# A change to a kernel

A Trainium2 kernel in raw Bass. Each change is traced through the code before it is run; then its result is given, and at the end why.

## The inputs

From the reference program:

~~~python
D_MODEL = 1024
BATCH = 1
SEQ = 1024
DEPTH = 1
CHUNK = 64
Q_BLOCK = 128
EPS = 1e-6
CONV_CH = D_MODEL
CONV_WIDTH = 31
MLA_HEADS = 8
QK_NOPE = 128
QK_ROPE = 64
V_DIM = 128
Q_LORA = D_MODEL // 4
KV_LORA = D_MODEL // 4
ROPE_THETA = 10000.0
PEER_HEADS = 8
PEER_KEYS = 128
PEER_EXPERTS = PEER_KEYS * PEER_KEYS
PEER_QDIM = 256
PEER_TOPK = 16
TOKEN_BLOCK = 128
IN_SIZES = (CONV_CH, CONV_CH, Q_LORA, KV_LORA, QK_ROPE, D_MODEL, D_MODEL)
IN_COLS = sum(IN_SIZES)
IN_SPLITS = [int(i) for i in np.cumsum(IN_SIZES)[:-1]]
kernel_name = "hybrid_conformer_mla_peer_block"
_drawn_inputs = setup_inputs
def setup_inputs(seed: int = 0) -> dict:
    key = jax.random.key(seed)
    ks = jax.random.split(key, 24)
    def nrm(k, shape, scale):
        return jax.random.normal(k, shape, dtype=jnp.float32) * scale
    def gain(k, shape):
        return 1.0 + nrm(k, shape, 0.02)
    L = DEPTH
    return {
        "x": nrm(ks[0], (BATCH, SEQ, D_MODEL), 1.0),
        "norm_mix_g": gain(ks[1], (L, D_MODEL)),
        "w_in": nrm(ks[2], (L, D_MODEL, IN_COLS), D_MODEL ** -0.5),
        "b_gate": nrm(ks[3], (L, 2, D_MODEL), 0.02),
        "conv_dw": nrm(ks[4], (L, CONV_WIDTH, CONV_CH), CONV_WIDTH ** -0.5),
        "conv_dw_b": nrm(ks[5], (L, CONV_CH), 0.02),
        "conv_ln_g": gain(ks[6], (L, CONV_CH)),
        "conv_ln_b": nrm(ks[7], (L, CONV_CH), 0.02),
        "conv_w_pw": nrm(ks[8], (L, CONV_CH, D_MODEL), CONV_CH ** -0.5),
        "q_norm_g": gain(ks[9], (L, Q_LORA)),
        "w_q_up": nrm(ks[10], (L, Q_LORA, MLA_HEADS * (QK_NOPE + QK_ROPE)), Q_LORA ** -0.5),
        "kv_norm_g": gain(ks[11], (L, KV_LORA)),
        "w_kv_up": nrm(ks[12], (L, KV_LORA, MLA_HEADS * (QK_NOPE + V_DIM)), KV_LORA ** -0.5),
        "mla_w_o": nrm(ks[13], (L, MLA_HEADS * V_DIM, D_MODEL), (MLA_HEADS * V_DIM) ** -0.5),
        "w_out": nrm(ks[14], (L, D_MODEL, D_MODEL), D_MODEL ** -0.5),
        "norm_ffn_g": gain(ks[15], (L, D_MODEL)),
        "peer_w_q": nrm(ks[16], (L, D_MODEL, PEER_HEADS * PEER_QDIM), D_MODEL ** -0.5),
        "peer_sub_keys": nrm(ks[17], (L, PEER_HEADS, 2, PEER_KEYS, PEER_QDIM // 2), (PEER_QDIM // 2) ** -0.5),
        "peer_u": nrm(ks[18], (L, PEER_EXPERTS, D_MODEL), D_MODEL ** -0.5),
        "peer_v": nrm(ks[19], (L, PEER_EXPERTS, D_MODEL), D_MODEL ** -0.5),
        "norm_final_g": gain(ks[20], (D_MODEL,)),
    }
def setup_inputs(seed=0):
    import zlib
    import numpy as np
    out = dict(_drawn_inputs(seed))
    spreads = {}
    factors = {'norm_mix_g': 6.937,
     'b_gate': 8.0,
     'conv_dw_b': 4.627,
     'conv_ln_g': 7.296,
     'conv_ln_b': 8.0,
     'q_norm_g': 8.0,
     'kv_norm_g': 8.0,
     'norm_ffn_g': 8.0,
     'peer_w_q': 3.954,
     'peer_sub_keys': 3.959,
     'peer_u': 4.358,
     'peer_v': 3.944,
     'norm_final_g': 2.951}
    for name, (base, spread) in spreads.items():
        noise = np.random.default_rng([zlib.crc32(name.encode()), seed]).standard_normal(out[name].shape)
        drawn = base * np.exp(spread * noise) if base else spread * noise
        out[name] = __import__('jax').numpy.asarray(drawn.astype(out[name].dtype))
    for name, factor in factors.items():
        out[name] = (out[name] * factor).astype(out[name].dtype)
    return out
~~~

## The kernel

This version passes the check below. Parts that the changes do not touch are left out, as marked.

~~~python
import math
import numpy as np
P = 128
D = 1024
T = 1024
KC = D // P
HALF = 512
TAPS = 31
HEADS = 8
NOPE, ROPE, VDIM = 128, 64, 128
LORA = 256
LC = LORA // P
# ... lines 13 to 39 left out
J_ROUTER = J_NORM_H + 1
R_JOBS = 8
R_QUERY, R_SCORE, R_HIDDEN = 0, 3, (2, 5, 6, 7)
ROUTER_AHEAD = 34
J_SEL = J_ROUTER + 8 * R_JOBS + 2
J_G = J_SEL + 3
G_TOK = 8
G_BATCH = 64
G_BLOCKS = T // G_BATCH
# ... lines 49 to 51 left out
AHEAD = ROUTER_AHEAD + 2 * G_BLOCKS + 2
GROUPS_AHEAD = AHEAD // GROUP
J_BEHIND_G = J_G + G_BLOCKS // 2 * G_JOBS
J_AHEAD = J_BEHIND_G + 2
STEP_JOBS = GROUP + KC
# ... lines 57 to 69 stand in the diff
    def at(name, shape, kib, dt=f32):
        return nc.alloc_sbuf_tensor_at(name, shape, dt, offset=base + int(kib * 1024))
    in_hi = at("in_hi", [P, KC, T], 0, f32r)
# ... lines 73 to 108 left out
    ones, ident, iota = tabs[:, 0, :], tabs[:, 1, :], tabs[:, 2, :]
# ... lines 110 to 116 left out
    best_key = at("best_key", [P, 2, QT, TOPK], 146, u32)
# ... lines 118 to 123 left out
    top_pos = at("top_pos", [P, QT, TOPK], 181.5, u32)
    pos_a = at("pos_a", [P, QT, TOPK], 182, u32)
    pos_b = at("pos_b", [P, QT, TOPK], 182.5, u32)
    pos_af = at("pos_af", [P, QT, TOPK], 183)
    pos_bf = at("pos_bf", [P, QT, TOPK], 183.5)
    shifted = at("shifted", [P, QT, TOPK], 184)
# ... lines 130 to 138 stand in the diff
    v_hi = at("v_hi", [P, GROUP, D], 129, f32r)
    v_lo = at("v_lo", [P, GROUP, D], 137, f32r)
    v_raw = at("v_raw", [P, 2, D], 145)
# ... lines 142 to 144 left out
    g_raw = at("g_raw", [P, 2, G_BLOCKS, GROUP * G_BATCH], 177)
# ... lines 146 to 151 left out
    ahead_out = at("ahead_out", [P, 2, T], 24)
    g_dram = nc.dram_tensor("g_dram", [G_BLOCKS, P, P * G_BATCH], f32).ap()
    h_dram = nc.dram_tensor("h_dram", [P, KC, T], f32).ap()
    gate_dram = nc.dram_tensor("gate_dram", [16, P, T], f32).ap()
# ... lines 156 to 162 stand in the diff
        w_hi_ready=1, w_split=1, gate_out=2, gate_in=2, gate_used=1, u_ready=1, conv_ready=1,
# ... lines 164 to 170 stand in the diff
    for name, n in names.items():
        made = [nc.alloc_semaphore(f"{name}{k}" if n > 1 else name) for k in range(n)]
        S[name] = made if n > 1 else made[0]
    job_done, slot_free = S["job_done"], S["slot_free"]
    def wait_job(eng, j):
        eng.wait_ge(job_done, j + 1)
    def wait_slot(eng, j, rounds=0):
        eng.wait_ge(slot_free[j % 4], rounds + j // 4)
    def wait_read(eng, j, rounds=0):
        eng.wait_ge(slot_free[j % 4], rounds + (j // 4 + 1))
    def flat(ap):
        return ap.rearrange("p a b -> p (a b)")
# ... lines 183 to 188 stand in the diff
    def _(sp):
        sp.dma_start(tabs[:], tables).then_inc(S["tabs_in"], 16)
        for k in range(4):
            sp.dma_start(raw[:, 2 * k:2 * k + 2, :], xT[:, 2 * k:2 * k + 2, :]).then_inc(S["x_in"][k], 16)
        sp.dma_start(vec[:], vecs).then_inc(S["vec_in"], 16)
        for k in range(4):
            if k == 2:
                sp.dma_start(rot[:], rotary).then_inc(S["rot_in"], 16)
            sp.dma_start(flat(wring[:, k]), wproj[k]).then_inc(S["w_in"][k], 16)
        def load_w(w, i=0):
            sp.dma_start(flat(wring[:, w % 4]), wproj[i * 4 + w]).then_inc(S["w_in"][w % 4], 16)
# ... lines 200 to 202 left out
        sp.dma_start(flat(hw_q[:]), whead[0, 0]).then_inc(S["hw_q_in"], 16)
        sp.dma_start(flat(hw_kv[:]), whead[0, 1]).then_inc(S["hw_kv_in"], 16)
        with sp.Fori(0, 5) as i:
# ... lines 206 to 214 left out
        with sp.Fori(0, 3) as i:
# ... lines 216 to 218 left out
            gate_store(k, more=k < 14)
        def load_gate(n, i=0):
            sp.dma_start(gate[:, n % 2], gate_dram[i * 4 + n]).then_inc(S["gate_in"][n % 2], 16)
# ... lines 222 to 228 stand in the diff
        wait_job(sp, J_LN_MEAN)
        load_gate(1)
        def branch_loads(m, i=0):
# ... lines 232 to 237 left out
        with sp.Fori(0, 3) as i:
# ... lines 239 to 243 left out
        for k in range(4):
            sp.dma_start(act[:, 2 * k:2 * k + 2, :], xT[:, 2 * k:2 * k + 2, :]).then_inc(S["x_again"][k], 16)
# ... lines 246 to 248 left out
        sp.dma_start(keys[:], keysT).then_inc(S["keys_in"], 16)
        sp.wait_ge(S["xn_ready"], 2 * KC)
        sp.dma_start(h_dram, act[:]).then_inc(S["h_out"], 16)
        sp.wait_ge(S["h_out"], 16)
        def load_ahead(n, i=0, step=0):
            sp.dma_start(flat(ahead_raw[:, n % 2]), uT[i * step + n]).then_inc(S["u_in"][n % 2], 16)
        def tile_ahead(n, j, i=0, step=0, jstep=0, more=True, between=None):
# ... lines 256 to 261 left out
            sp.dma_start(ahead_dram[i * step + n], ahead_out[:, n % 2]).then_inc(S["ahead_out"][n % 2], 16)
# ... lines 263 to 271 left out
        with sp.Fori(0, 3) as i:
# ... lines 273 to 276 left out
        for m in range(2):
            tile_ahead(ROUTER_AHEAD - 2 + m, J_SEL - 2 + m)
        def g_loads(i):
            for q in range(4):
                def g_store():
                    wait_read(sp, J_G + 5 * q + 3, i * (G_JOBS // 4))
                    sp.dma_start(g_dram[i * 2 + q // 2],
                                 gblock[:, q // 2].rearrange("p a t -> p (a t)")).then_inc(S["g_out"][q // 2], 16)
                tile_ahead(ROUTER_AHEAD + q, J_G + 5 * q + 4, i, 4, G_JOBS, between=g_store if q % 2 else None)
        with sp.Fori(0, G_BLOCKS // 2) as i:
            g_loads(i)
        for k in range(2):
            sp.wait_ge(S["g_out"][k], 16 * G_BLOCKS // 2)
            sp.wait_ge(S["ahead_out"][k], 16 * (AHEAD // 2 - 1))
        def load_u(e, k):
            sp.dma_start(flat(u_raw[:, k]), uT[e]).then_inc(S["u_in"][k], 16)
        def load_v(e, k):
            sp.dma_start(v_raw[:, k], vtab[e]).then_inc(S["v_in"][k], 16)
# ... lines 295 to 301 stand in the diff
                load_v(s * 4 + (2 * k + n), n)
# ... lines 303 to 322 stand in the diff
                load_v(s * 4 + (2 * k + n), n)
            if more_g:
                sp.wait_ge(S["a_ready"], s * 4 + 2 * k)
# ... lines 326 to 330 left out
        load_u(AHEAD, 0)
        load_u(AHEAD + 1, 1)
        sp.wait_ge(S["a_ready"], AHEAD - GROUP)
        load_g(GROUPS_AHEAD, 0)
        for n in range(GROUP):
            sp.wait_ge(S["u_split"], AHEAD + n + 1)
            load_u(AHEAD + 2 + n, n)
        with sp.Fori(GROUPS_AHEAD // 2, GROUPS // 2 - 1) as s:
# ... lines 339 to 342 left out
        for c in range(KC):
            sp.wait_ge(S["final_ready"], c + 1)
            sp.dma_start(outT[:, c, :], act[:, c, :]).then_inc(S["y_out"], 16)
        sp.wait_ge(S["y_out"], 16 * KC)
    @block.tensor
    def _(pe):
# ... lines 349 to 365 left out
        def ones_sum(j, tiles):
# ... lines 367 to 376 left out
            pe.nop().then_inc(job_done, 1)
        def total_sum(j, adds, tile):
            wait_slot(pe, j)
            pe.wait_ge(S["add_done"], adds)
            for half in range(2):
                cols = slice(half * HALF, (half + 1) * HALF)
                last = mm(ps[:, j % 4, cols], ones, tile[:, cols], start=True, stop=True)
            last.then_inc(job_done, 1)
        def square_tiles(n):
            first = used["sq"]
            used["sq"] += n
            return [(k + 1, squares[:, k % 2, :]) for k in range(first, first + n)]
        def wait_chunk(c, first=0):
            pe.wait_ge(S["xlo_odd" if c % 2 else "xlo_even"], first // 2 + c // 2 + 1)
        pe.wait_ge(S["tabs_in"], 16)
# ... lines 392 to 406 left out
        ones_sum(J_NORM_Q, square_tiles(LC))
        ones_sum(J_NORM_KV, square_tiles(LC))
        with pe.Fori(0, 8) as i:
# ... lines 410 to 419 stand in the diff
            half = u % 2
            if u < 6:
                w, first, tile = ((hw_q, P, 0), (hw_q, 0, 0), (hw_kv, 0, 2))[u // 2]
                for c in range(LC):
                    last = mm(unit_bank, w[:, c, first:first + P], latent[:, tile + c, half * HALF:(half + 1) * HALF],
                              start=c == 0, stop=c == LC - 1)
            else:
                for t in range(QT // 2):
                    tok = slice(half * HALF + t * P, half * HALF + (t + 1) * P)
                    for c in range(LC):
                        last = mm(unit_bank[:, t * P:(t + 1) * P], latent[:, 2 + c, tok], hw_kv[:, c, P:2 * P],
                                  start=c == 0, stop=c == LC - 1)
            last.then_inc(S["unit_done"], 1)
        def scores(s, par, i):
            if i == 0:
                pe.wait_ge(S["unit_read"], s * 16 + (par * 8 + 6))
                pe.wait_ge(S["q_rope_ready"], s * 4 + (par * 2 + 2))
            rows = slice(i * P, (i + 1) * P)
            width = (i + 1) * P
            for c0 in range(0, width, HALF):
                cols = slice(c0, min(width, c0 + HALF))
                mm(ps[:, i % 2, cols], q_nope[:, par, rows], k_nope[:, par, cols], start=True, stop=False)
                last = mm(ps[:, i % 2, cols], q_rope[:, par, rows], k_rope[:, cols], start=False, stop=True)
            last.then_inc(S["s_ready"], 1)
        def attention_step(s, par, i, has_next=True):
# ... lines 445 to 455 left out
            if has_next:
                unit(*following, i)
            if i == 0:
                pe.wait_ge(S["unit_read"], s * 16 + (par * 8 + 8))
# ... lines 460 to 462 left out
            for b in range(i + 1):
                last = mm(out_bank[:, (i % 4) * P:(i % 4 + 1) * P], v_head[:, par, b, :], probsT[:, i % 2, b, :],
                          start=b == 0, stop=b == i)
            last.then_inc(S["pv_done"], 1)
        pe.wait_ge(S["lat_normed"], 4)
# ... lines 468 to 475 stand in the diff
            for par in range(2):
                for i in range(QT):
                    attention_step(s, par, i)
        for par in range(2):
# ... lines 480 to 488 left out
        with pe.Fori(0, 2) as i:
            for k in range(4):
                project(J_CONVOUT + k, W_CONVOUT + k, in_hi, in_lo, i, S["y_split"] if k == 0 else None)
        with pe.Fori(0, 2) as i:
# ... lines 493 to 503 left out
        pe.wait_ge(S["keys_in"], 16)
# ... lines 505 to 541 left out
        for m in range(2):
            hidden_single(J_SEL - 2 + m, ROUTER_AHEAD - 2 + m)
        pe.wait_ge(S["sel_ready"], HEADS)
        for n in range(3):
            j = J_SEL + n
# ... lines 547 to 550 left out
        with pe.Fori(0, G_BLOCKS // 2) as i:
            for q in range(4):
                def g_job(r):
# ... lines 554 to 562 stand in the diff
                g_job(1)
                wait_slot(pe, j, i * (G_JOBS // 4))
                pe.wait_ge(S["u_split"], i * 4 + (ROUTER_AHEAD + q + 1))
# ... lines 566 to 569 left out
        for m in range(2):
            hidden_single(J_BEHIND_G + m, AHEAD - 2 + m)
# ... lines 572 to 575 left out
        def value_job(j, rounds, hi, lo, place, c):
            wait_slot(pe, j, rounds)
            for half in range(2):
                cols = slice(half * HALF, (half + 1) * HALF)
                for n in range(GROUP):
                    feats = slice(c * P, (c + 1) * P)
                    last = three_passes(ps[:, j % 4, cols], hi[:, n, feats], lo[:, n, feats],
                                        a_hi[:, place, n, cols], a_lo[:, place, n, cols], n == 0, n == GROUP - 1)
# ... lines 584 to 601 left out
        for n in range(GROUP):
            pe.wait_ge(S["u_split"], AHEAD + n + 1)
# ... lines 604 to 611 left out
    def _(sc):
        fn = nc.scalar.activation
        count = {"sq": 0, "rstd": 0}
        def square(tile):
# ... lines 616 to 619 left out
            fn(squares[:, n % 2, :], tile, ACT.Square).then_inc(S["sq_ready"], 1)
        def root():
            count["rstd"] += 1
            sc.wait_ge(S["var_ready"], count["rstd"])
            fn(rstd[:], rstd[:], ACT.Sqrt).then_inc(S["rstd_ready"], 1)
        def w_hi_copy(w, i=0):
            sc.wait_ge(S["w_in"][w % 4], i * 16 + (w // 4 + 1) * 16)
            fn(flat(w_split_place(w)[0]), flat(wring[:, w % 4]), ACT.Copy).then_inc(S["w_hi_ready"], 1)
        def normed_hi(hi, first):
            for c in range(KC):
                sc.wait_ge(S["xn_ready"], first + c + 1)
                fn(hi[:, c, :], normed[:, c % 4, :], ACT.Copy).then_inc(S["xhi_ready"], 1)
        for c in range(KC):
            if c % 2 == 0:
                sc.wait_ge(S["x_in"][c // 2], 16)
# ... lines 635 to 639 left out
        sc.wait_ge(S["vec_in"], 16)
        for k in range(5):
# ... lines 642 to 644 left out
            if k < 4:
                square(ps[:, j % 4, :])
                fn(latent[:, k, :], ps[:, j % 4, :], ACT.Copy).then_inc(slot_free[j % 4], 1)
        root()
        root()
        with sc.Fori(0, 4) as i:
            for n in range(2):
# ... lines 652 to 654 left out
                fn(gate[:, n, :], ps[:, j % 4, :], ACT.Sigmoid).then_inc(slot_free[j % 4], 1)
                w_hi_copy(W_GLU + 2 * n + 2, i)
                wait_job(sc, i * 4 + (j + 1))
                fn(conv[:, bass.ds(i * 2 + n, 1), PAD:].rearrange("p a t -> p (a t)"), ps[:, (j + 1) % 4, :],
                   ACT.Copy).then_inc(slot_free[(j + 1) % 4], 1)
                w_hi_copy(W_GLU + 2 * n + 3, i)
        def gate_job(k, i=0, more=True):
# ... lines 662 to 666 left out
            fn(gate[:, k % 2, :], ps[:, (J_GATE + k) % 4, :], ACT.Sigmoid,
               bias=vec[:, bass.ds(i * 4 + (V_BM + k), 1)]).then_inc(slot_free[(J_GATE + k) % 4], 1)
# ... lines 669 to 671 left out
            gate_job(k)
        with sc.Fori(0, 2) as i:
            for k in range(4, 8):
# ... lines 675 to 684 stand in the diff
            fn(out, ps[:, 3, 0:HALF], ACT.Copy, scale=SCALE if u < 4 else 1.0).then_inc(S["unit_read"], 1)
        def exps(s, par, i):
            n = s * 16 + (par * 8 + i)
# ... lines 688 to 691 left out
            fn(probs[:, i % 2, 0:width], ps[:, i % 2, 0:width], ACT.Exp, bias=negmax[:, i % 2:i % 2 + 1],
               accum_out=expsum[:, i % 2:i % 2 + 1]).then_inc(S["exp_ready"], 1)
        def copy_out(s, par, part):
            sc.wait_ge(S["pv_done"], s * 16 + (par * 8 + 4 * part + 4))
            cols = slice(part * HALF, (part + 1) * HALF)
            fn(in_hi[:, bass.ds(s * 2 + par, 1), cols].rearrange("p a t -> p (a t)"), ps[:, 3, HALF:T],
               ACT.Copy).then_inc(S["o_copied"], 1)
        def attention_step(s, par, i, has_next=True, first=False):
# ... lines 700 to 707 left out
            if i == 0 and not first:
                copy_out(*((s, 0) if par else (s - 1, 1)), 1)
            sc.wait_ge(S["pt_ready"], n + 1)
            width = (i + 1) * P
            fn(probsT[:, i % 2, 0:i + 1, :].rearrange("p b k -> p (b k)"), ps[:, 2, 0:width],
               ACT.Copy).then_inc(S["pt_copied"], 1)
# ... lines 714 to 723 stand in the diff
                attention_step(0, par, i, first=par + i == 0)
        with sc.Fori(1, HEADS // 2 - 1) as s:
            for par in range(2):
                for i in range(QT):
                    attention_step(s, par, i)
        for par in range(2):
# ... lines 730 to 758 left out
        for c in range(KC):
            fn(in_hi[:, c, :], conv[:, c, PAD:], ACT.Copy).then_inc(S["y_hi_ready"], 1)
            if c == 0:
                w_hi_copy(W_CONVOUT + 1)
        for c in range(KC):
# ... lines 764 to 766 left out
            fn(m_hi[:, c, :], merged[:, c, :], ACT.Copy).then_inc(S["m_hi_ready"], 1)
# ... lines 768 to 773 left out
        def split_wq(n, i=0):
            w = W_ROUTER + n
            sc.wait_ge(S["w_in"][w % 4], i * 16 + (w // 4 + 1) * 16)
            fn(flat(wq_hi[:, n % 2]), flat(wring[:, w % 4]), ACT.Copy).then_inc(S["wq_hi_ready"], 1)
# ... lines 778 to 782 left out
        def ahead_hi_copy(e, i=0, step=0):
            sc.wait_ge(S["u_in"][e % 2], i * (8 * step) + (e // 2 + 1) * 16)
            fn(flat(ahead_hi[:, e % 2]), flat(ahead_raw[:, e % 2]), ACT.Copy).then_inc(S["u_hi_ready"], 1)
        def ahead_gelu(e, j, i=0, step=0, jstep=0, more=True):
            wait_job(sc, i * jstep + j)
            if e >= 2 or not isinstance(i, int):
                sc.wait_ge(S["ahead_out"][e % 2], i * (8 * step) + e // 2 * 16)
            fn(ahead_out[:, e % 2, :], ps[:, j % 4, :], ACT.Gelu_apprx_tanh).then_inc(slot_free[j % 4], 1)
            if more:
                ahead_hi_copy(e + 2, i, step)
        def router_head(i, h, more_w=True):
            for k in range(2):
                j = J_ROUTER + R_JOBS * h + R_QUERY + k
                wait_job(sc, i * (2 * R_JOBS) + j)
                fn(query[:, k, :], ps[:, j % 4, :], ACT.Copy).then_inc(slot_free[j % 4], 1)
# ... lines 798 to 801 left out
            sc.wait_ge(S["shifted_ready"], i * 2 + h + 1)
            fn(weight[:], shifted[:], ACT.Exp).then_inc(S["weight_exp"], 1)
# ... lines 804 to 807 left out
        with sc.Fori(1, 3) as i:
# ... lines 809 to 811 left out
        router_head(3, 1, more_w=False)
        for m in range(2):
            ahead_gelu(ROUTER_AHEAD - 2 + m, J_SEL - 2 + m)
# ... lines 815 to 821 stand in the diff
                if q % 2 == 0 and not first:
                    sc.wait_ge(S["g_out"][b], i * 16)
                for r in range(4):
                    j = J_G + 5 * q + r
# ... lines 826 to 832 stand in the diff
            g_blocks(i)
        def u_hi_copy(e, k, s=0):
            sc.wait_ge(S["u_in"][k], s * 32 + (e // 2 + 1) * 16)
            fn(flat(u_hi[:, k]), flat(u_raw[:, k]), ACT.Copy).then_inc(S["u_hi_ready"], 1)
        def gelu(j, s, e):
            wait_job(sc, s * 20 + j)
            sc.wait_ge(S["a_split"], s * 4 + e - 1)
            fn(hidden[:, e % 2, :], ps[:, j % 4, :], ACT.Gelu_apprx_tanh).then_inc(slot_free[j % 4], 1)
        def a_hi_copy(s, e, place):
            sc.wait_ge(S["a_ready"], s * 4 + e + 1)
            fn(a_hi[:, place, e % 2, :], hidden[:, e % 2, :], ACT.Copy).then_inc(S["a_hi_ready"], 1)
        def v_hi_copy(s, e, place=v_hi):
            sc.wait_ge(S["v_in"][e % 2], s * 32 + (e // 2 + 1) * 16)
            fn(place[:, e % 2, :], v_raw[:, e % 2, :], ACT.Copy).then_inc(S["v_hi_ready"], 1)
# ... lines 847 to 853 left out
        ahead_gelu(AHEAD - 2, J_BEHIND_G, more=False)
        a_hi_copy(0, 0, 0)
        a_hi_copy(0, 1, 0)
        ahead_gelu(AHEAD - 1, J_BEHIND_G + 1, more=False)
# ... lines 858 to 892 left out
    def _(pool):
        def wq_lo_sub(n, i=0):
            pool.wait_ge(S["wq_hi_ready"], i * 4 + n + 1)
            nc.gpsimd.tensor_tensor(flat(wq_lo[:, n % 2]), flat(wring[:, (W_ROUTER + n) % 4]), flat(wq_hi[:, n % 2]),
                                    ALU.subtract).then_inc(S["wq_split"], 1)
        def ahead_lo_sub(e, i=0, step=0):
            pool.wait_ge(S["u_hi_ready"], i * step + e + 1)
            nc.gpsimd.tensor_tensor(flat(ahead_lo[:, e % 2]), flat(ahead_raw[:, e % 2]), flat(ahead_hi[:, e % 2]),
                                    ALU.subtract).then_inc(S["u_split"], 1)
# ... lines 902 to 907 left out
        def w_lo_sub(w, i=0, step=4):
            pool.wait_ge(S["w_hi_ready"], i * step + (w + 1))
            hi, lo = w_split_place(w)
            nc.gpsimd.tensor_tensor(flat(lo), flat(wring[:, w % 4]), flat(hi), ALU.subtract).then_inc(S["w_split"], 1)
        def lo_odd(lo, hi, first):
            for c in range(1, KC, 2):
                pool.wait_ge(S["xhi_ready"], first + c + 1)
                nc.gpsimd.tensor_tensor(lo[:, c, :], normed[:, c % 4, :], hi[:, c, :],
                                        ALU.subtract).then_inc(S["xlo_odd"], 1)
# ... lines 917 to 920 left out
        with pool.Fori(0, 4) as i:
            for n in range(2):
# ... lines 923 to 927 left out
                nc.gpsimd.tensor_tensor(out, out, gate[:, n, :], ALU.mult).then_inc(S["u_ready"], 1)
# ... lines 929 to 932 left out
        def add(out, first, second):
# ... lines 934 to 936 left out
            nc.gpsimd.tensor_tensor(out, first, second, ALU.add).then_inc(S["add_done"], 1)
        def add_square(c):
# ... lines 939 to 941 left out
            if c:
                first = squares[:, (n - 2) % 2, :] if c == 1 else total[:]
                add(total[:], first, squares[:, (n - 1) % 2, :])
                pool.wait_ge(S["add_done"], added["tiles"])
                pool.nop().then_inc(S["sq_used"], 2 if c == 1 else 1)
# ... lines 947 to 965 left out
        ahead_lo_sub(0)
        ahead_lo_sub(1)
        with pool.Fori(0, 3) as i:
            router_head(i, 0)
# ... lines 970 to 978 stand in the diff
    def _(v):
        dv = nc.vector
        step = S["dve_step"]
# ... lines 982 to 994 left out
        def rstd_of(j, width):
            wait_job(v, j)
            dv.tensor_scalar(rstd[:], ps[:, j % 4, :], 1.0 / width, EPS, ALU.mult, ALU.add).then_inc(slot_free[j % 4], 1)
# ... lines 998 to 1001 left out
        def normed_split(src, gain, lo, hi, first):
            even, odd = (lambda n: v.wait_ge(S["xlo_even"], first // 2 + n),
                         lambda n: v.wait_ge(S["xlo_odd"], first // 2 + n))
            for c in range(KC):
                if c >= 4:
                    (odd if c % 2 else even)(c // 2 - 1)
                dv.scalar_tensor_tensor(normed[:, c % 4, :], src[:, c, :], vec[:, gain + c:gain + c + 1], rstd[:],
                                        ALU.mult, ALU.mult).then_inc(S["xn_ready"], 1)
                if c % 2:
                    v.wait_ge(S["xhi_ready"], first + c)
                    dv.tensor_tensor(lo[:, c - 1, :], normed[:, (c - 1) % 4, :], hi[:, c - 1, :],
                                     ALU.subtract).then_inc(S["xlo_even"], 1)
            even(KC // 2)
            odd(KC // 2)
        for k in range(4):
            v.wait_ge(S["x_in"][k], 16)
        rstd_of(J_NORM_X, D)
        v.wait_ge(S["vec_in"], 16)
        normed_split(raw, V_GMIX, in_lo, in_hi, 0)
        v.nop().then_inc(S["u_ready"], 2)
# ... lines 1022 to 1024 left out
        v.wait_ge(S["rot_in"], 16)
        dv.tensor_tensor(conv_sum[0:ROPE, 0, :], ps[0:ROPE, j % 4, :], rot[0:ROPE, :], ALU.mult)
        dv.tensor_tensor(conv_sum[0:ROPE, 1, :], ps[ROPE:P, j % 4, :], rot[ROPE:P, :],
                         ALU.mult).then_inc(slot_free[j % 4], 1)
# ... lines 1029 to 1031 left out
        for lat, (j, g) in enumerate(((J_NORM_Q, V_QG), (J_NORM_KV, V_KG))):
            rstd_of(j, LORA)
            for c in range(LC):
                dv.scalar_tensor_tensor(latent[:, 2 * lat + c, :], latent[:, 2 * lat + c, :], vec[:, g + c:g + c + 1],
                                        rstd[:], ALU.mult, ALU.mult).then_inc(S["lat_normed"], 1)
            v.wait_ge(S["lat_normed"], 2 * lat + 2)
        with v.Fori(0, 4) as i:
            end = enter_loop(i, 2 * TAPS)
            v.wait_ge(S["u_ready"], i * 2 + 4)
            def tile(n, k):
                return conv[:, bass.ds(i * 2 + n, 1), k:k + T].rearrange("p a t -> p (a t)")
            def tap(n, k):
                return vec[:, bass.ds(i * (2 * TAPS) + (V_DW + n * TAPS + k), 1)]
            for k in range(TAPS):
                for n in range(2):
                    if k == 0:
                        ins = dv.tensor_scalar(conv_sum[:, n, :], tile(n, 0), tap(n, 0),
                                               vec[:, bass.ds(i * 2 + (V_DWB + n), 1)], ALU.mult, ALU.add)
                    else:
                        out = tile(n, PAD) if k == PAD else conv_sum[:, n, :]
                        ins = dv.scalar_tensor_tensor(out, tile(n, k), tap(n, k), conv_sum[:, n, :],
                                                      ALU.mult, ALU.add)
                    link(ins, back=1)
# ... lines 1055 to 1062 stand in the diff
                ins = dv.scalar_tensor_tensor(turned[:, n, :], ps[part, 3, 0:HALF], SCALE, rot[part, half],
                                              ALU.mult, ALU.mult)
            link(ins)
            v.nop().then_inc(S["unit_read"], 1)
            dv.tensor_tensor(q_rope[:, par, half], turned[:, 0, :], turned[:, 1, :],
                             ALU.add).then_inc(S["q_rope_ready"], 1)
            v.wait_ge(S["q_rope_ready"], s * 4 + (par * 2 + u + 1))
# ... lines 1070 to 1075 left out
        def split_out(s, par, part):
            v.wait_ge(S["o_copied"], s * 4 + (par * 2 + part + 1))
            cols = slice(part * HALF, (part + 1) * HALF)
            out = [x[:, bass.ds(s * 2 + par, 1), cols].rearrange("p a t -> p (a t)") for x in (in_lo, in_hi)]
            dv.tensor_tensor(out[0], ps[:, 3, HALF:T], out[1], ALU.subtract).then_inc(S["o_split"], 1)
        def attention_step(s, par, i, has_next=True, first=False):
# ... lines 1082 to 1089 left out
            dv.tensor_scalar(probs[:, i % 2, 0:width], probs[:, i % 2, 0:width], expsum[:, i % 2:i % 2 + 1],
                             None, ALU.mult).then_inc(S["p_ready"], 1)
            if has_next and i in (1, 2):
                turn(*following, i - 1)
            if i == 4:
                split_out(s, par, 0)
# ... lines 1096 to 1103 stand in the diff
            for i in range(QT):
                attention_step(0, par, i, first=par + i == 0)
        with v.Fori(1, HEADS // 2 - 1) as s:
# ... lines 1107 to 1111 left out
        for par in range(2):
# ... lines 1113 to 1117 left out
        def mla_branch(c):
# ... lines 1119 to 1121 left out
            dv.tensor_tensor(merged[:, c, :], ps[:, j % 4, :], gate[:, c % 2, :],
                             ALU.mult).then_inc(slot_free[j % 4], 1)
            wait_read(v, j)
            v.nop().then_inc(S["gate_used"], 1)
        wait_job(v, J_LN_MEAN)
        dv.tensor_scalar(rstd[:], ps[:, J_LN_MEAN % 4, :], 1.0 / D, None,
                         ALU.mult).then_inc(slot_free[J_LN_MEAN % 4], 1)
        wait_read(v, J_LN_MEAN)
        for c in range(KC):
            dv.tensor_tensor(conv[:, c, PAD:], conv[:, c, PAD:], rstd[:], ALU.subtract).then_inc(S["centred"], 1)
# ... lines 1132 to 1134 left out
        for c in range(KC):
            dv.tensor_tensor(conv[:, c, PAD:], conv[:, c, PAD:], rstd[:], ALU.mult).then_inc(S["ln_ready"], 1)
        for c in range(4, KC):
            mla_branch(c)
        for c in range(KC):
            v.wait_ge(S["y_hi_ready"], c + 1)
            dv.tensor_tensor(in_lo[:, c, :], conv[:, c, PAD:], in_hi[:, c, :], ALU.subtract).then_inc(S["y_split"], 1)
        v.wait_ge(S["y_split"], KC)
        for c in range(KC):
# ... lines 1144 to 1146 left out
            dv.tensor_tensor(gate[:, c % 2, :], ps[:, j % 4, :], gate[:, c % 2, :],
                             ALU.mult).then_inc(slot_free[j % 4], 1)
# ... lines 1149 to 1152 left out
            v.nop().then_inc(S["gate_used"], 1)
            v.wait_ge(S["m_hi_ready"], c + 1)
            dv.tensor_tensor(m_lo[:, c, :], merged[:, c, :], m_hi[:, c, :], ALU.subtract).then_inc(S["m_split"], 1)
        for c in range(KC):
            j = J_OUT + c
            v.wait_ge(S["x_again"][c // 2], 16)
            wait_job(v, j)
            dv.tensor_tensor(act[:, c, :], ps[:, j % 4, :], act[:, c, :], ALU.add).then_inc(slot_free[j % 4], 1)
            wait_read(v, j)
            v.nop().then_inc(S["h_ready"], 1)
# ... lines 1163 to 1173 left out
        with v.Fori(0, HEADS) as h:
            end = enter_loop(h, 25)
            for k in range(2):
# ... lines 1177 to 1189 left out
                v.nop().then_inc(slot_free[j % 4], 1)
# ... lines 1191 to 1216 left out
            dv.tensor_tensor(shifted[:], top[:], top[:, :, 0:1].to_broadcast([P, QT, TOPK]),
                             ALU.subtract).then_inc(S["shifted_ready"], 1)
# ... lines 1219 to 1226 left out
            for n, pos in enumerate((pos_af, pos_bf)):
                link(dv.tensor_tensor(pick[:], iota16, wide(pos[:], TOPK), ALU.is_equal))
                link(dv.tensor_tensor(pick[:], pick[:], tall(best_keyf[:, n], TOPK), ALU.mult))
                link(dv.tensor_reduce(sel[:, n, :, bass.ds(h * TOPK, TOPK)], pick[:], AX.X, ALU.add))
            v.wait_ge(S["weight_exp"], h + 1)
            link(dv.tensor_reduce(wsum[:, 0, :], weight[:], AX.X, ALU.add))
            link(dv.reciprocal(wsum[:, 1, :], wsum[:, 0, :]))
            dv.tensor_tensor(sel[:, 2, :, bass.ds(h * TOPK, TOPK)], weight[:],
                             wsum[:, 1, :].unsqueeze(2).to_broadcast([P, QT, TOPK]),
# ... lines 1236 to 1253 stand in the diff
            dv.tensor_tensor(flat(u_lo[:, k]), flat(u_raw[:, k]), flat(u_hi[:, k]), ALU.subtract).then_inc(S["u_split"], 1)
        def v_lo_sub(s, e, hi=v_hi, lo=v_lo):
            v.wait_ge(S["v_hi_ready"], s * 4 + e + 1)
            dv.tensor_tensor(lo[:, e % 2, :], v_raw[:, e % 2, :], hi[:, e % 2, :],
                             ALU.subtract).then_inc(S["v_split"], 1)
        def weigh(j, s, e):
            if e % 2 == 0:
                v.wait_ge(S["g_in"][(e // 2) % 2], s * 16 + (e // 4 + 1) * 16)
            if j is None:
                v.wait_ge(S["hid_in"][e % 2], s * 32 + (e // 2 + 1) * 16)
            else:
                wait_read(v, j, s * 5)
            h3 = hidden[:, e % 2, :].rearrange("p (b t) -> p b t", t=G_BATCH)
            g3 = g_raw[:, (e // 2) % 2, :, (e % 2) * G_BATCH:(e % 2 + 1) * G_BATCH]
            dv.tensor_tensor(h3, h3, g3, ALU.mult).then_inc(S["a_ready"], 1)
        def a_lo_sub(s, e, slot):
            v.wait_ge(S["a_hi_ready"], s * 4 + e + 1)
            dv.tensor_tensor(a_lo[:, slot, e % 2, :], hidden[:, e % 2, :], a_hi[:, slot, e % 2, :],
                             ALU.subtract).then_inc(S["a_split"], 1)
        def expert_step(s, k, has_next=True, more_u=True, before=STEP_JOBS):
# ... lines 1274 to 1282 left out
                    a_lo_sub(s, 2 * k + 2 + n, (k + 1) % 2)
                j += GROUP
            accumulate(s, j, STEP_JOBS // 2, before)
# ... lines 1286 to 1292 stand in the diff
        def ahead_group(s, k):
            for n in range(GROUP):
                v_lo_sub(s, 2 * k + n, v_hi_odd if k else v_hi, v_lo_odd if k else v_lo)
            for n in range(GROUP):
                weigh(None, s, 2 * k + n)
            for n in range(GROUP):
# ... lines 1299 to 1305 stand in the diff
            accumulate(s, J_AHEAD - KC, 4, KC)
            ahead_group(s, 1)
            accumulate(s, J_AHEAD, 4, KC)
        accumulate(0, J_EXP - KC, 4, KC)
        u_lo_sub(0, AHEAD)
        u_lo_sub(0, AHEAD + 1)
        for n in range(GROUP):
            weigh(J_EXP + n, 0, AHEAD + n)
            u_lo_sub(0, AHEAD + 2 + n)
        for n in range(GROUP):
            a_lo_sub(0, AHEAD + n, 0)
        expert_step(GROUPS_AHEAD // 2, 0, before=STEP_JOBS + GROUP)
        expert_step(GROUPS_AHEAD // 2, 1)
        with v.Fori(GROUPS_AHEAD // 2 + 1, GROUPS // 2 - 1) as s:
# ... lines 1320 to 1322 left out
        expert_step(GROUPS // 2 - 1, 1, has_next=False, before=KC)
        rstd_of(J_NORM_OUT, D)
        for c in range(KC):
            dv.scalar_tensor_tensor(act[:, c, :], act[:, c, :], vec[:, V_GFIN + c:V_GFIN + c + 1], rstd[:],
                                    ALU.mult, ALU.mult).then_inc(S["final_ready"], 1)
    block_cm.__exit__(None, None, None)
def kernel(**inputs):
# ... lines 1330 to 1336 left out
    w_in = a["w_in"][0]
    glu_a, glu_b = w_in[:, 0:D], w_in[:, D:2 * D]
    at = 2 * D
# ... lines 1340 to 1382 left out
~~~

## The check

Each version is built for the chip and then run in the instruction-level simulator with its race detector on. The run must end, and the outputs must be finite and agree with the reference within bounds. A version can fail by a data race, a semaphore race, a deadlock, NaN or inf, wrong values, a read of memory that it has not written, or a refusal by the build. The simulator fills memory that was never written with NaN and refuses most reads of bytes that still belong to an earlier tile.

## Change 1, to the kernel above

~~~diff
--- before.py
+++ after.py
@@ -57,13 +57,15 @@
 J_EXP = J_AHEAD + GROUPS_AHEAD * KC
 J_STEP = J_EXP + GROUP - STEP_JOBS * GROUPS_AHEAD
 J_NORM_OUT = J_EXP + (GROUPS - GROUPS_AHEAD) * STEP_JOBS
+FIRST_HEAD = (2, 3, 4, 5, 0, 1, 6, 7)
+W_SHIFT = 2.0 ** 15
 V_GMIX, V_BM, V_BC, V_DWB, V_LNG, V_LNB, V_QG, V_KG, V_GFFN, V_GFIN = 0, 8, 16, 24, 32, 40, 48, 50, 52, 60
 V_DW = 68
 V_COLS = V_DW + KC * TAPS
 def build(nc, xT, wproj, whead, keysT, uT, vtab, vecs, tables, rotary, outT):
     import concourse.bass as bass
     from concourse import mybir
-    f32, f32r, u32 = mybir.dt.float32, mybir.dt.float32r, mybir.dt.uint32
+    f32, f32r, f16, u32 = mybir.dt.float32, mybir.dt.float32r, mybir.dt.float16, mybir.dt.uint32
     ALU, ACT, AX = mybir.AluOpType, mybir.ActivationFunctionType, mybir.AxisListType
     mm = nc.tensor.matmul
     base = (nc.sbuf_base + 31) // 32 * 32
@@ -130,9 +132,12 @@
     weight = at("weight", [P, QT, TOPK], 184.5)
     wsum = at("wsum", [P, 2, QT], 185)
     sel = at("sel", [P, 3, QT, P], 189)
-    selT = at("selT", [P, 3, T], 97)
-    hot2 = at("hot2", [P, 2, G_TOK, P], 109)
-    hot1 = at("hot1", [P, 2, G_TOK, P], 117)
+    selT = at("selT", [P, 2, T], 97)
+    w16 = at("w16", [P, 2, T], 105, f16)
+    hot2 = at("hot2", [P, 2, G_TOK, P], 109, f16)
+    hot1 = at("hot1", [P, 2, G_TOK, P], 113, f16)
+    hot1_hi = at("hot1_hi", [P, 2, G_TOK, P], 117, f16)
+    hot1_lo = at("hot1_lo", [P, 2, G_TOK, P], 121, f16)
     gblock = at("gblock", [P, 2, P, G_BATCH], 125)
     a_hi = at("a_hi", [P, 2, GROUP, T], 97, f32r)
     a_lo = at("a_lo", [P, 2, GROUP, T], 113, f32r)
@@ -156,7 +161,7 @@
     ahead_dram = nc.dram_tensor("ahead_dram", [AHEAD, P, T], f32).ap()
     ps = nc.alloc_psum_tensor("ps", [P, 4, T], f32)
     names = dict(
-        tabs_in=1, vec_in=1, rot_in=1, x_in=4, x_again=4, w_in=4, hw_q_in=1, hw_kv_in=1, unit_done=1, unit_read=1, q_rope_ready=1, keys_in=1, u_in=2, v_in=2, g_in=2, g_out=2, y_out=1, h_out=1, h_in=1, ahead_out=2, hid_in=2,
+        tabs_in=1, vec_in=1, rot_in=1, x_in=4, x_again=4, w_in=4, hw_q_in=1, hw_kv_in=1, unit_done=1, unit_read=1, q_rope_ready=1, keys_in=1, u_in=2, v_in=2, g_in=2, g_out=2, y_out=1, h_out=1, h_in=4, ahead_out=2, hid_in=2,
         job_done=1, slot_free=4,
         sq_ready=1, sq_used=1, add_done=1, var_ready=1, rstd_ready=1,
         lat_normed=1, krope_ready=1,
@@ -164,7 +169,7 @@
         s_ready=1, max_ready=1, exp_ready=1, p_ready=1, pt_ready=1, pt_copied=1, pv_done=1, o_copied=1, o_split=1,
         centred=1, ln_ready=1, silu_ready=1, y_hi_ready=1, y_split=1, merged_ready=1, m_hi_ready=1, m_split=1, h_ready=1,
         xn_ready=1, xhi_ready=1, xlo_even=1, xlo_odd=1, wq_hi_ready=1, wq_split=1,
-        shifted_ready=1, weight_exp=1, sel_ready=1, selT_ready=1, hot_ready=1,
+        shifted_ready=1, weight_exp=1, sel_ready=1, selT_ready=1, w_hi16_ready=1, w_lo16_ready=1, hot1_ready=1, hot_ready=1, hot_lo_ready=1,
         a_ready=1, a_hi_ready=1, a_split=1, u_hi_ready=1, u_split=1, v_hi_ready=1, v_split=1,
         final_ready=1, dve_step=1)
     S = {}
@@ -183,6 +188,9 @@
     def w_split_place(w):
         hi, lo = (w1_hi, w1_lo) if w < W_MLAOUT else (w2_hi, w2_lo)
         return hi[:, w % 2], lo[:, w % 2]
+    def token_weights(part, i, n):
+        tok = bass.ds(i * (2 * G_BATCH) + n * G_TOK, G_TOK)
+        return w16[:, part, tok].unsqueeze(2).to_broadcast([P, G_TOK, P])
     block_cm = nc.Block()
     block = block_cm.__enter__()
     @block.sync
@@ -222,7 +230,7 @@
         sp.wait_ge(S["gate_out"][0], 16 * 8)
         load_gate(0)
         with sp.Fori(1, HEADS) as h:
-            sp.wait_ge(S["unit_done"], h * 8 - 4)
+            sp.wait_ge(S["unit_done"], h * 8 - 2)
             sp.dma_start(flat(hw_q[:]), whead[h, 0]).then_inc(S["hw_q_in"], 16)
             sp.wait_ge(S["unit_done"], h * 8)
             sp.dma_start(flat(hw_kv[:]), whead[h, 1]).then_inc(S["hw_kv_in"], 16)
@@ -295,7 +303,7 @@
         def load_g(g, k):
             cols = g_dram.rearrange("b p (g c) -> g p b c", c=GROUP * G_BATCH)
             sp.dma_start(g_raw[:, k], cols[g]).then_inc(S["g_in"][k], 16)
-        def ahead_loads(s, k, first=False):
+        def ahead_v_g_loads(s, k, first=False):
             for n in range(GROUP):
                 if not first:
                     sp.wait_ge(S["v_split"], s * 4 + 2 * k - 1 + n)
@@ -303,20 +311,25 @@
             if not isinstance(s, int):
                 sp.wait_ge(S["a_ready"], s * 4 + 2 * k - 2)
             load_g(s * 2 + k, k)
+        def hidden_loads(s, k, first=False):
             for n in range(GROUP):
                 if not first:
                     sp.wait_ge(S["a_split"], s * 4 + 2 * k - 1 + n)
                 sp.dma_start(hidden[:, n], ahead_dram[s * 4 + (2 * k + n)]).then_inc(S["hid_in"][n], 16)
-        ahead_loads(0, 0, first=True)
+        ahead_v_g_loads(0, 0, first=True)
+        hidden_loads(0, 0, first=True)
+        ahead_v_g_loads(0, 1)
         for m in range(2):
             tile_ahead(AHEAD - 2 + m, J_BEHIND_G + m, more=False)
         for k in range(2):
             sp.wait_ge(S["ahead_out"][k], 16 * AHEAD // 2)
-        ahead_loads(0, 1)
-        sp.dma_start(act[:], h_dram).then_inc(S["h_in"], 16)
+        for k in range(4):
+            sp.dma_start(act[:, 2 * k:2 * k + 2, :], h_dram[:, 2 * k:2 * k + 2, :]).then_inc(S["h_in"][k], 16)
+        hidden_loads(0, 1)
         with sp.Fori(1, GROUPS_AHEAD // 2) as s:
-            ahead_loads(s, 0)
-            ahead_loads(s, 1)
+            for k in range(2):
+                ahead_v_g_loads(s, k)
+                hidden_loads(s, k)
         def expert_loads(s, k, more_u=True, more_g=True):
             for n in range(GROUP):
                 sp.wait_ge(S["v_split"], s * 4 + 2 * k - 1 + n)
@@ -410,10 +423,10 @@
             for k in range(4):
                 project(J_GLU + k, W_GLU + k, in_hi, in_lo, i)
         unit_bank, out_bank = ps[:, 3, 0:HALF], ps[:, 3, HALF:T]
-        def unit(s, par, u, wait_free=True):
-            if wait_free:
-                pe.wait_ge(S["unit_read"], s * 16 + (par * 8 + u))
-            if u == 0:
+        def unit(s, par, u, place=None):
+            if place != 0:
+                pe.wait_ge(S["unit_read"], s * 16 + (par * 8 + (u if place is None else place)))
+            if u == 0 or place == 0:
                 pe.wait_ge(S["hw_q_in"], s * 32 + (par + 1) * 16)
             if u == 4:
                 pe.wait_ge(S["hw_kv_in"], s * 32 + (par + 1) * 16)
@@ -468,8 +481,8 @@
         pe.wait_ge(S["krope_ready"], 1)
         for j in range(J_LN_MEAN - 4, J_LN_MEAN):
             wait_read(pe, j)
-        for u in range(8):
-            unit(0, 0, u, wait_free=u > 0)
+        for place, u in enumerate(FIRST_HEAD):
+            unit(0, 0, u, place)
         scores(0, 0, 0)
         scores(0, 0, 1)
         with pe.Fori(0, HEADS // 2 - 1) as s:
@@ -554,9 +567,11 @@
                     j = J_G + 5 * q + r
                     wait_slot(pe, j, i * (G_JOBS // 4))
                     pe.wait_ge(S["hot_ready"], i * 16 + (4 * q + r + 1))
+                    pe.wait_ge(S["hot_lo_ready"], i * 16 + (4 * q + r + 1))
                     for t in range(G_TOK):
-                        last = mm(ps[:, j % 4, t * P:(t + 1) * P], hot2[:, r % 2, t, :], hot1[:, r % 2, t, :],
-                                  start=True, stop=True)
+                        out = ps[:, j % 4, t * P:(t + 1) * P]
+                        mm(out, hot2[:, r % 2, t, :], hot1_hi[:, r % 2, t, :], start=True, stop=False)
+                        last = mm(out, hot2[:, r % 2, t, :], hot1_lo[:, r % 2, t, :], start=False, stop=True)
                     last.then_inc(job_done, 1)
                 j = J_G + 5 * q + 4
                 g_job(0)
@@ -675,10 +690,10 @@
                 gate_job(k, i)
         for k in range(12, 16):
             gate_job(k, more=k < 14)
-        def unit_copy(s, par, u):
+        def unit_copy(s, par, u, place=None):
             if u < 2:
                 return
-            sc.wait_ge(S["unit_done"], s * 16 + (par * 8 + u + 1))
+            sc.wait_ge(S["unit_done"], s * 16 + (par * 8 + (u if place is None else place) + 1))
             half = slice((u % 2) * HALF, (u % 2 + 1) * HALF)
             out = (q_nope[:, par, half], k_nope[:, par, half],
                    v_head[:, par, (u % 2) * 4:(u % 2 + 1) * 4, :].rearrange("p t v -> p (t v)"))[u // 2 - 1]
@@ -714,10 +729,10 @@
             if has_next:
                 unit_copy(*following, i)
         sc.nop().then_inc(S["pt_copied"], 1)
-        for u in range(8):
+        for place, u in enumerate(FIRST_HEAD):
             if u == 6:
                 sc.wait_ge(S["conv_ready"], KC)
-            unit_copy(0, 0, u)
+            unit_copy(0, 0, u, place)
         exps(0, 0, 0)
         for par in range(2):
             for i in range(QT):
@@ -815,7 +830,10 @@
         for n in range(3):
             j = J_SEL + n
             wait_job(sc, j)
-            fn(selT[:, n, :], ps[:, j % 4, :], ACT.Copy).then_inc(slot_free[j % 4], 1)
+            if n < 2:
+                fn(selT[:, n, :], ps[:, j % 4, :], ACT.Copy).then_inc(slot_free[j % 4], 1)
+            else:
+                fn(w16[:, 0, :], ps[:, j % 4, :], ACT.Copy, scale=W_SHIFT).then_inc(S["w_hi16_ready"], 1)
         def g_blocks(i, first=False):
             for q in range(4):
                 b = q // 2
@@ -826,7 +844,8 @@
                     wait_job(sc, i * G_JOBS + j)
                     tok = slice(G_TOK * (4 * (q % 2) + r), G_TOK * (4 * (q % 2) + r + 1))
                     fn(gblock[:, b, :, tok].rearrange("p a t -> p t a"),
-                       ps[:, j % 4, :].rearrange("p (t a) -> p t a", a=P), ACT.Copy).then_inc(slot_free[j % 4], 1)
+                       ps[:, j % 4, :].rearrange("p (t a) -> p t a", a=P), ACT.Copy,
+                       scale=1.0 / W_SHIFT).then_inc(slot_free[j % 4], 1)
                 ahead_gelu(ROUTER_AHEAD + q, J_G + 5 * q + 4, i, 4, G_JOBS)
         g_blocks(0, first=True)
         with sc.Fori(1, G_BLOCKS // 2) as i:
@@ -970,9 +989,17 @@
             router_head(i, 1)
         router_head(3, 0)
         router_head(3, 1, more_w=False)
-        with pool.Fori(0, (AHEAD - ROUTER_AHEAD) // 2) as i:
-            for k in range(2):
-                ahead_lo_sub(ROUTER_AHEAD + k, i, 2)
+        ahead_lo_sub(ROUTER_AHEAD)
+        pool.wait_ge(S["w_lo16_ready"], 1)
+        with pool.Fori(0, G_BLOCKS // 2) as i:
+            for q in range(4):
+                for r in range(4):
+                    pool.wait_ge(S["hot1_ready"], i * 16 + (4 * q + r + 1))
+                    nc.gpsimd.tensor_tensor(hot1_lo[:, r % 2], hot1[:, r % 2], token_weights(1, i, 4 * q + r),
+                                            ALU.mult).then_inc(S["hot_lo_ready"], 1)
+                    if r == 1:
+                        ahead_lo_sub(ROUTER_AHEAD + 1 + q, i, 4)
+        ahead_lo_sub(AHEAD - 1)
         for c in range(KC):
             add_square(c)
     @block.vector
@@ -1055,8 +1082,8 @@
             v.wait_ge(step, chain["base"] + chain["n"])
             v.nop().then_inc(S["conv_ready"], 2)
         leave_loop(end, 2 * TAPS, 4)
-        def turn(s, par, u):
-            v.wait_ge(S["unit_done"], s * 16 + (par * 8 + u + 1))
+        def turn(s, par, u, place=None):
+            v.wait_ge(S["unit_done"], s * 16 + (par * 8 + (u if place is None else place) + 1))
             half = slice(u * HALF, (u + 1) * HALF)
             for n in range(2):
                 part = slice(n * ROPE, (n + 1) * ROPE)
@@ -1096,8 +1123,8 @@
             if i == 0 and not first:
                 split_out(*((s, 0) if par else (s - 1, 1)), 1)
         v.nop().then_inc(S["o_split"], 1)
-        turn(0, 0, 0)
-        turn(0, 0, 1)
+        turn(0, 0, 0, FIRST_HEAD.index(0))
+        turn(0, 0, 1, FIRST_HEAD.index(1))
         row_max(0, 0, 0)
         per = 4 * QT + 4
         for par in range(2):
@@ -1236,18 +1263,27 @@
                              ALU.mult).then_inc(S["sel_ready"], 1)
             v.wait_ge(S["sel_ready"], h + 1)
         leave_loop(end, 25, HEADS)
-        for n in range(3):
+        v.wait_ge(S["w_hi16_ready"], 1)
+        j = J_SEL + 2
+        dv.scalar_tensor_tensor(w16[:, 1, :], ps[:, j % 4, :], W_SHIFT, w16[:, 0, :], ALU.mult,
+                                ALU.subtract).then_inc(S["w_lo16_ready"], 1)
+        v.wait_ge(S["w_lo16_ready"], 1)
+        v.nop().then_inc(slot_free[j % 4], 1)
+        for n in range(2):
             wait_read(v, J_SEL + n)
+        iota8 = iota.unsqueeze(1).to_broadcast([P, G_TOK, P])
         with v.Fori(0, G_BLOCKS // 2) as i:
             for q in range(4):
                 for r in range(4):
                     wait_job(v, i * G_JOBS + (J_G + 5 * q + r - (2 if r >= 2 else 3)))
-                    for t in range(G_TOK):
-                        tok = bass.ds(i * (2 * G_BATCH) + ((4 * q + r) * G_TOK + t), 1)
-                        dv.tensor_scalar(hot2[:, r % 2, t, :], iota, selT[:, 1, tok], None, ALU.is_equal)
-                        last = dv.tensor_scalar(hot1[:, r % 2, t, :], iota, selT[:, 0, tok], selT[:, 2, tok],
-                                                ALU.is_equal, ALU.mult)
-                    last.then_inc(S["hot_ready"], 1)
+                    def index(n):
+                        tok = bass.ds(i * (2 * G_BATCH) + (4 * q + r) * G_TOK, G_TOK)
+                        return selT[:, n, tok].unsqueeze(2).to_broadcast([P, G_TOK, P])
+                    dv.tensor_tensor(hot1[:, r % 2], iota8, index(0), ALU.is_equal).then_inc(S["hot1_ready"], 1)
+                    dv.tensor_tensor(hot2[:, r % 2], iota8, index(1), ALU.is_equal)
+                    v.wait_ge(S["hot1_ready"], i * 16 + (4 * q + r + 1))
+                    dv.tensor_tensor(hot1_hi[:, r % 2], hot1[:, r % 2], token_weights(0, i, 4 * q + r),
+                                     ALU.mult).then_inc(S["hot_ready"], 1)
         def u_lo_sub(s, e):
             v.wait_ge(S["u_hi_ready"], s * 4 + e + 1)
             k = e % 2
@@ -1286,7 +1322,9 @@
         def accumulate(s, j, rounds, before):
             for c in range(KC):
                 wait_job(v, s * (rounds * 4) + (j + c))
-                if before:
+                if not before:
+                    v.wait_ge(S["h_in"][c // 2], 16)
+                else:
                     wait_read(v, j + c - before, s * rounds)
                 dv.tensor_tensor(act[:, c, :], ps[:, (j + c) % 4, :], act[:, c, :],
                                  ALU.add).then_inc(slot_free[(j + c) % 4], 1)
@@ -1299,7 +1337,6 @@
                 a_lo_sub(s, 2 * k + n, k)
         ahead_group(0, 0)
         ahead_group(0, 1)
-        v.wait_ge(S["h_in"], 16)
         accumulate(0, J_AHEAD, 4, 0)
         with v.Fori(1, GROUPS_AHEAD // 2) as s:
             ahead_group(s, 0)
~~~

### Trace

**Step 1. Hunks in order.**
- Constants: `FIRST_HEAD`, `W_SHIFT`, dtype `f16`.
- SBUF 97–125 KiB: `selT` shrinks; `w16`, f16 `hot2`, `hot1`, `hot1_hi`, `hot1_lo` appear.
- Semaphores: `h_in` 1→4; new `w_hi16_ready`, `w_lo16_ready`, `hot1_ready`, `hot_lo_ready`.
- `token_weights`: 8-token broadcast of `w16`.
- SP: the `hw_q` reload waits `h*8 - 2`; `ahead_loads` splits in two and is reordered; the `act` reload becomes four DMAs.
- PE: head 0 units run by place; g jobs use two f16 passes.
- ScalarE: unit copies by place; weights go to `w16[:, 0]`; `gblock` copy is scaled.
- Pool: builds `hot1_lo`, interleaved with `ahead_lo_sub`.
- VectorE: `turn` by place; low weights; three wide one-hot operations; `h_in` waits in `accumulate`.

**Step 2. Layout.** `selT` is 2·1024·4 = 8 KiB, 97–105. `w16` is 2·1024·2 = 4 KiB, 105–109. Each hot tile is 2·8·128·2 = 4 KiB: 109, 113, 117, 121, ending at 125 where `gblock` begins. No overlap, and the old span was also 97–125. Semaphores grow by seven; the printed names come to far fewer than 256.

**Step 3. Head 0 order.** Places 0..7 run u = 2,3,4,5,0,1,6,7. PE place 0 skips `unit_read` but takes `hw_q_in`≥16; u=4 takes `hw_kv_in`≥16. Place 1 waits `unit_read`≥1, from the ScalarE copy of u=2, which waited `unit_done`≥1. Place 4 waits 4; `turn(0,0,0,4)` waits `unit_done`≥5 and its nop makes `unit_read` 5. `turn(0,0,1,5)` waits 6. u=6 at place 6 waits `conv_ready` and `unit_done`≥7. One bank, one unit at a time, so no increment can stand in for another. `scores` at `unit_read`≥6 has exactly u=2..5,0,1 behind it, plus `q_rope_ready`≥2.

**Step 4. Is `hw_q` overwritten early?** In head 0 its last reader is place 5, so `unit_done`≥6 is needed; h=1 gives 8−2 = 6. For later heads readers end at h*8−4, so the new wait is only later. Head h's u=0 comes after all units of head h−1, so no cycle forms.

**Step 5. What did the old order add?** Formerly u=2 followed `turn(0,0,1)`, hence the whole conv loop on VectorE. Now `q_nope` and `k_nope` can be written while conv runs. If their bytes alias conv operands, that is a race. Their placement is in omitted lines. `v_head` keeps its explicit `conv_ready` wait. No printed line shows an overlap; this remains a residual risk.

**Step 6. Low weights.** ScalarE writes `w16[:, 0]` from slot (J_SEL+2)%4 scaled by 2^15; a weight of at most 1 becomes at most 32768, inside f16. VectorE waits `w_hi16_ready`, reads the same slot with one PSUM tensor and one SBUF tensor, and writes scaled minus hi. ScalarE's read is complete by then, so there is no bank collision. The slot is released once, by the nop after `w_lo16_ready`; job J_SEL+6 sees the same count as before. Hi plus lo keeps about 22 bits, and the residual absolute error is tiny after dividing by 2^15.

**Step 7. One-hot loop.** Trip i=0, q=0, r=0: VectorE writes `hot1[:,0]` (`hot1_ready` 1), `hot2[:,0]`, waits `hot1_ready`≥1, writes `hot1_hi` (`hot_ready` 1). The same-engine read is closed by that wait. `hot2` carries no increment of its own; the PSUM page of the Trainium skill calls the VectorE queue strict FIFO, and the later `hot1_hi` carries `hot_ready`. Pool waits `hot1_ready`≥1 and `w_lo16_ready`, and raises `hot_lo_ready` to 1. PE waits both.
Reuse at r=2: VectorE waits job J_G+5q, which read buffer 0 and had itself waited on `hot_lo_ready`; Pool's read of `hot1[:,0]` is therefore over. At q=1, r=0 the wait is J_G+2, again the previous user. Pool's write of `hot1_lo[:,0]` follows `hot1_ready`, which follows that job wait. Last trip i=7, q=3, r=3: counts reach 7·16+16 = 128 on all three semaphores. Token offset i·128+(4q+r)·8 ends at 896+120+8 = 1024, in bounds.

**Step 8. Accumulation.** Each t does hi with start=True, then lo with start=False on the same 128 columns, before the next t. The Trainium skill's PSUM page says a `first_mm` clears the bank's bits but not the data. Earlier columns are already complete, so clearing loses nothing. f16 operands with fp32 PSUM output are proper, and `scale=1.0 / W_SHIFT` undoes the shift exactly.

**Step 9. Pool ordering.** Low subtractions: 34, then 35+q+4i for 35..66, then 67: 34 in all, as before with AHEAD = 68. Can they block? At q=1, `ahead_lo_sub(36)` needs the hi copy after gelu 34, from job J_G+4. Of Pool's work, that job needs only q=0 `hot1_lo` tiles and lo 34, all issued earlier on Pool. PE's hidden job 35 needs lo 35, issued after r=1 of q=0. The final trip's 66 needs gelu 64, at i=7, q=2. No cycle.

**Step 10. SP reordering.** `ahead_v_g_loads(0, 1)` waits `v_split` 1 and 2 before the last two `tile_ahead` stores. Could those depend on the stores? VectorE's low subs need only v loads and v hi copies. `a_hi_copy(0, 0, 0)` needs `a_ready`, after those low subs, so the hi copies must precede it on ScalarE in a kernel that ran; only gelu 66 stands there, and it wants `ahead_out[0]`≥33·16, already stored. No deadlock appears. `g_raw[:, 1]` occupies 185–193: `gblock` is drained by the `g_out` waits and `sel` has been transposed. `v_raw` reuse is guarded by `v_split`. `act` still follows both full `ahead_out` waits.

**Step 11. `h_in`.** Chunk c waits `h_in[c//2]`≥16, and DMA k covers 2k and 2k+1. Only the first `accumulate` passes before=0. VectorE reaches it after group (0,1), whose hidden loads need `a_split` 1 and 2 from group (0,0): available.

**Step 12. Weighing.** Every printed handoff closes. The riskiest new access is the early `q_nope`/`k_nope` write, whose addresses are hidden; among printed ones it is Pool's `hot1` read, closed by PE's `hot_lo_ready` wait before `job_done`. A pass is expected; a data race from step 5 is the chief alternative.

Verdict before the run: it passes the check (chance of passing: 78 in 100).

### Result

The version passed the check.

## Why change 1 passed

A near version failed with a data race:

~~~text
RaceCondition: Single-core race (core 0)
READ(hw_q_64) without proper synchronization with prior op WRITE(hw_q_64) that updates hw_q_in to 32, but this READ only waited on hw_q_in >= 16. The prior op is SDMA packets on HWDGE queue of SP (qSPDynamicHW) engines 0,1,2,3,4,5,6,7,8,9,10,11,12,13,14,15 (#67 on engine 0).
Prior Instruction I-307 :  SP DMACopy out=[dt.float32@hw_q_64_set:[[512, 128], [1, 512]], R64[SP_bcreg0_lo:SP_bcreg0_hi]] in=[dt.float32@whead_set:R[SP_tmp_305][[512, 128], [1, 512]], R64[SP_bcreg0_lo:SP_bcreg0_hi]] queue=qSPDynamicHW mode=Copy oob_is_err=True cce_op=AluOpType.bypass single_packet=False ant_dge_precooked=True  update:S[hw_q_in]+=16
[cut]
~~~

From that version to this one:

~~~diff
--- before.py
+++ after.py
@@ -231,5 +231,5 @@
         load_gate(0)
         with sp.Fori(1, HEADS) as h:
-            sp.wait_ge(S["unit_done"], h * 8 - 4)
+            sp.wait_ge(S["unit_done"], h * 8 - 2)
             sp.dma_start(flat(hw_q[:]), whead[h, 0]).then_inc(S["hw_q_in"], 16)
             sp.wait_ge(S["unit_done"], h * 8)
~~~

The place where this could most easily break is the reload of `hw_q` for the second head. With `FIRST_HEAD = (2, 3, 4, 5, 0, 1, 6, 7)`, head 0 reads `hw_q` at places 0 and 1 (u=2, 3) and again at places 4 and 5 (u=0, 1). Its last reader therefore finishes at `unit_done` 6. For h=1, `sp.wait_ge(S["unit_done"], h * 8 - 2)` waits for exactly 6, so the DMA starts after that reader. Later heads run u=0..7 in order; their `hw_q` readers end at h*8-4, so the new wait is merely later.

The near version kept `h * 8 - 4`, which is 4 for h=1. Places 4 and 5 could then still be reading. Its message fits: I-307, the SP DMA into `hw_q_64`, updates `hw_q_in` to 32, while a read waited only on `hw_q_in >= 16`, the value head 0 uses. The reader's id is cut; it is likely the u=0 or u=1 matmul at places 4 and 5.

The deciding rule, that a reload must wait for the last reader in the new order, comes from the code; the race report confirms it. The order of the old kernel, u=0..7, made 4 sufficient there. No chip run is shown.

The trace in hindsight. The forecast was right. Step 4 decided it: it set the last head-0 reader at place 5, needed `unit_done`≥6, and matched that to 8−2. Step 3 supplied the order behind it. Step 5 rested on the left-out addresses of `q_nope` and `k_nope`, as it said. The passing check settles that doubt for the simulator: their earlier writes raised no reported race with the conv loop. Step 12 ranked that hidden access as the riskiest and left the `hw_q` reload out of its ranking, although the near version failed there. The load reordering of step 10 leaned partly on ScalarE lines not printed; the pass shows no deadlock in the simulator.

To carry over. When a change reorders the readers of a buffer that is reloaded behind a counting semaphore, recount at which value the last reader finishes in the new order, and check that the reload waits for at least that value.
